# A change to a kernel

A Trainium2 kernel in Tile. Each change is traced through the code before it is run; then its result is given, and at the end why.

## The inputs

From the reference program:

~~~python
D_MODEL = 1024
BATCH = 1
SEQ = 256
DEPTH = 2
GRID_W = 64
CTX_LEN = 256
HEAD_DIM = 64
N_HEADS_TOTAL = D_MODEL // HEAD_DIM
A_HEADS = N_HEADS_TOTAL // 2
A_KV_HEADS = A_HEADS // 4
A_REP = A_HEADS // A_KV_HEADS
B_HEADS = N_HEADS_TOTAL // 4
C_HEADS = N_HEADS_TOTAL // 4
DIFF_DIM = HEAD_DIM // 2
WIN_H_MAX = 8
WIN_W = 16
Q_BLOCK = 128
FFN_DIM = ((8 * D_MODEL // 3 + 127) // 128) * 128
ROPE_THETA = 10000.0
EPS = 1e-6
IN_SIZES = (A_HEADS * HEAD_DIM, A_KV_HEADS * HEAD_DIM, A_KV_HEADS * HEAD_DIM,
            B_HEADS * HEAD_DIM, B_HEADS * HEAD_DIM, B_HEADS * HEAD_DIM,
            C_HEADS * HEAD_DIM, C_HEADS * HEAD_DIM, C_HEADS * HEAD_DIM)
IN_COLS = A_HEADS * HEAD_DIM + 2 * A_KV_HEADS * HEAD_DIM + 3 * B_HEADS * HEAD_DIM + 3 * C_HEADS * HEAD_DIM
N_META = 16
BLOCK = 128
N_PAD = BLOCK - N_META
FOX_HEADS = 8
FOX_HEAD_DIM = D_MODEL // 16
FOX_WIDTH = FOX_HEADS * FOX_HEAD_DIM
GLA_HEADS = 4
GLA_WIDTH = D_MODEL // 2
GLA_DK = GLA_DV // 2
def setup_inputs(seed=0):
    out = dict(first_inputs(seed))
    for name, value in second_inputs(seed + 1).items():
        if name != "x":
            out[name + "_2"] = value
    return out
def setup_inputs(seed=0):
    import zlib
    import numpy as np
    out = dict(_drawn_inputs(seed))
    spreads = {}
    factors = {'g_norm1': 8.0,
     'gq_a': 8.0,
     'gk_a': 8.0,
     'gq_b': 8.0,
     'gk_b': 8.0,
     'rpb_b': 8.0,
     'gq_c': 8.0,
     'gk_c': 8.0,
     'lambda_q1': 6.446,
     'lambda_k1': 5.477,
     'lambda_q2': 5.983,
     'lambda_k2': 3.208,
     'g_subln': 22.815,
     'g_norm2': 5.505,
     'conv_b': 5.971,
     'g_gla_out_2': 95.966,
     'g_post_ffn1_2': 24.032,
     'g_pre_ffn2_2': 22.549,
     'g_post_ffn2_2': 45.577,
     'w_alpha_up_2': 4.149,
     'b_alpha_2': 8.0,
     'b_f_2': 64.0,
     'g_pre_ffn1_2': 8.0,
     'g_pre_mix_2': 8.0,
     'g_post_mix_2': 26.657}
    for name, (base, spread) in spreads.items():
        noise = np.random.default_rng([zlib.crc32(name.encode()), seed]).standard_normal(out[name].shape)
        drawn = base * np.exp(spread * noise) if base else spread * noise
        out[name] = __import__('jax').numpy.asarray(drawn.astype(out[name].dtype))
    for name, factor in factors.items():
        out[name] = (out[name] * factor).astype(out[name].dtype)
    return out
~~~

## The kernel

This version passes the check below. Parts that the changes do not touch are left out, as marked.

~~~python
import math
from contextlib import ExitStack
import numpy as np
import concourse.bass as bass
import concourse.tile as tile
from concourse import mybir
F32 = mybir.dt.float32
F32R = mybir.dt.float32r
U8 = mybir.dt.uint8
AF = mybir.ActivationFunctionType
ALU = mybir.AluOpType
AX = mybir.AxisListType
P = 128
EPS = 1e-6
MASKED = -1.0e30
KC = 8
MM = 5
KD = 22
TX, TC, TM = 256, 256, 16
TH = TM + TX
_VEC = [
    ("b_ada", 48), ("g_norm1", 8), ("g_norm2", 8), ("conv_w0", 44), ("conv_w1", 44), ("conv_w2", 44),
    ("conv_b", 44), ("gq_a", 1), ("gk_a", 1), ("gq_b", 1), ("gk_b", 1), ("gq_c", 1), ("gk_c", 1),
    ("g_subln", 1), ("b_alpha", 2), ("b_f", 1), ("g_gla", 4), ("g_pre1", 8), ("g_post1", 8),
    ("g_prem", 8), ("g_postm", 8), ("g_pre2", 8), ("g_post2", 8),
]
_VOFF = {}
_n = 0
for _k, _w in _VEC:
    _VOFF[_k] = (_n, _w)
    _n += _w
NVEC = _n
_CON = [("ident", 128), ("ones", 128), ("ones128", 128), ("bd64", 128), ("bd32", 128), ("causal", 128)]
_COFF = {}
_n = 0
for _k, _w in _CON:
    _COFF[_k] = (_n, _w)
    _n += _w
NCON = _n
_CON1 = [("ca", 256), ("sa", 256), ("cc", 256), ("sc", 256), ("winmask", 64), ("rev", 128)]
_COFF1 = {}
_n = 0
for _k, _w in _CON1:
    _COFF1[_k] = (_n, _w)
    _n += _w
NCON1 = _n
IN1 = ("kc", "vc", "qc", "kc", "vc", "qc", "kb", "vb", "qb", "kb", "vb", "qb", "ka", "va", "qa", "qa", "qa", "qa")
LEVELS = (64, 32, 16, 8, 4, 2, 1)
def _constants():
    c, c1 = np.zeros((P, NCON), np.float32), np.zeros((P, NCON1), np.float32)
    def put(name, a):
        d, (o, w) = (c, _COFF[name]) if name in _COFF else (c1, _COFF1[name])
        d[:, o:o + w] = a
    i = np.arange(P)
    put("ident", np.eye(P))
    put("ones", np.full((P, P), 1.0 / 1024))
    put("ones128", np.full((P, P), 1.0 / 128))
    put("bd64", (i[:, None] // 64 == i[None, :] // 64) / 64.0)
    put("bd32", (i[:, None] // 32 == i[None, :] // 32) / 32.0)
    t = np.arange(TX)
    row, col = (t // 64).astype(np.float32), (t % 64).astype(np.float32)
    for nm, dim in (("a", 64), ("c", 32)):
        half = dim // 2
        inv = (np.float32(10000.0) ** (-np.arange(0, half, 2, dtype=np.float32) / np.float32(half))).astype(np.float32)
        ang = np.concatenate([row[:, None] * inv, col[:, None] * inv], -1).astype(np.float32)
        d = i % dim
        put("c" + nm, np.cos(ang).T[d // 2])
        put("s" + nm, np.sin(ang).T[d // 2] * np.where(d % 2 == 0, -1.0, 1.0)[:, None])
    qc = 63 - (i % 64)
    st = np.clip(qc - 8, 0, 48)
    kc = np.arange(64)
    put("winmask", np.where((kc[None] >= st[:, None]) & (kc[None] < st[:, None] + 16), 0.0, MASKED))
    put("causal", np.where(i[None, :] <= i[:, None], 0.0, MASKED))
    m = np.zeros((P, 8, P), np.float32)
    m[:, 0] = np.eye(P)
    s, q = i[:, None], i[None, :]
    for n, h in enumerate(LEVELS):
        m[:, n + 1] = (s // (2 * h) == q // (2 * h)) & (s // h % 2 == 0) & (q // h % 2 == 1)
    rev = np.zeros((P, P), np.float32)
    rev[i, (i // 64) * 64 + 63 - i % 64] = 1.0
    put("rev", rev)
    return c, c1, m.reshape(P, 8 * P)
def prep(v):
    f = lambda a: np.ascontiguousarray(a)
    d = {}
    def fm(a):
        n = a.shape[0]
        return a.reshape(n, KC, P).transpose(2, 1, 0)
# ... lines 89 to 94 left out
    d["w_ada"] = f(v["w_ada"])
    def tiles(w):
        l, k, m = w.shape
        return f(w.reshape(l, k // P, P, m // P, P).transpose(0, 3, 2, 1, 4).reshape(l, m // P, P, k))
    qa = np.concatenate([np.arange(64) + 64 * h for j in range(4) for h in (j, 4 + j)])
    w_in = v["w_in"]
    o = 512
    wk = {"ka": w_in[:, :, o:o + 128], "va": w_in[:, :, o + 128:o + 256]}
    o = 768
    for n in ("qb", "kb", "vb", "qc", "kc", "vc"):
        wk[n] = w_in[:, :, o:o + 256]
        o += 256
    wk["qa"] = w_in[:, :, :512][:, :, qa]
    parts = []
    for i, n in enumerate(IN1):
        j = IN1[:i].count(n)
        parts.append(wk[n][:, :, j * P:(j + 1) * P])
    d["w1_in"] = tiles(np.concatenate(parts, -1))
    d["w1_out"] = tiles(np.concatenate([v["w_out"][:, :512][:, qa], v["w_out"][:, 512:]], 1))
    d["w1_up"] = tiles(v["w_up"])
    d["w1_dn"] = tiles(v["w_down"])
    w = v["w_in_2"]
    c0 = np.cumsum([0, 512, 512, 512, 8, 256, 256, 512, 16, 512, 1024, 1024])
# ... lines 118 to 120 left out
    small[:, :, 32:48] = ga
    d["w2_in"] = tiles(np.concatenate([small, gq, gk, gv, fk, fv, fq, gr, ma, mb], -1))
    d["w2_fg"] = tiles(np.concatenate([v["w_fox_o_2"], v["w_gla_o_2"]], 1))
    d["w2_out"] = tiles(v["w_out_2"])
    for n in ("1", "2"):
        d["w2_up" + n] = tiles(v[f"w_ffn{n}_gu_2"])
        d["w2_dn" + n] = tiles(v[f"w_ffn{n}_down_2"])
    wal = np.zeros((2, 32, 256), np.float32)
    wal[:, :16] = v["w_alpha_up_2"]
    d["walpha"] = wal
    vec = np.zeros((2, P, NVEC), np.float32)
    def put(name, a):
        off, n = _VOFF[name]
        vec[:, :, off:off + n] = a.reshape(2, n, P).transpose(0, 2, 1)
# ... lines 135 to 142 left out
    for n in ("gq_c", "gk_c"):
        put(n, np.concatenate([v[n]] * 4, -1))
    put("g_subln", np.concatenate([v["g_subln"]] * 2, -1))
    put("b_alpha", v["b_alpha_2"])
    put("b_f", np.concatenate([v["b_f_2"], np.zeros((2, 120), np.float32)], -1))
# ... lines 148 to 151 left out
    d["vec"] = f(vec.transpose(1, 0, 2).reshape(P, 2 * NVEC))
    d["lamv"] = f(np.stack([v["lambda_q1"], v["lambda_k1"], v["lambda_q2"], v["lambda_k2"]], 1).reshape(1, 256))
    rp = np.zeros((2, 15, 4, 128), np.float32)
    rp[:, :, :, 48:79] = v["rpb_b"].transpose(0, 2, 1, 3)
# ... lines 156 to 158 left out
class Kern:
    def __init__(self, tc, ctx, A, out, dbg=None):
        self.tc, self.nc, self.A, self.out, self.dbg = tc, tc.nc, A, out, dbg or {}
        self.ctx = ctx
        self.pc = self.pool(ctx, "const", 1)
# ... lines 164 to 173 left out
    def pool(self, ctx, name, bufs, **k):
        return ctx.enter_context(self.tc.tile_pool(name=name, bufs=bufs, **k))
    def n(self, dt=F32, cols=512):
        return self.pool_n.tile([P, cols], dt, tag="n", name="n_t")
    def q(self, dt=F32, cols=2 * TH):
        return self.pool_q.tile([P, cols], dt, tag="q", name="q_t")
    def t(self, dt=F32, cols=544):
        return self.pool_t.tile([P, cols], dt, tag="t", name="t_t")
    def s(self, cols, dt=F32):
        return self.pool_s.tile([P, cols], dt, tag="s", name="s_t")
    def mmp(self):
        return self.ps_mm.tile([P, 512], F32, tag="mm", name="mm_t")
    def atp(self):
        return self.ps_at.tile([P, 512], F32, tag="at", name="at_t")
    def dump(self, name, ap):
        if name in self.dbg:
            self.nc.gpsimd.dma_start(self.dbg[name], ap)
    def vec(self, l, name, i=0, n=1):
        o, _ = _VOFF[name]
        o += l * NVEC + i
        return self.VEC[:, o:o + n]
    def con(self, name):
        if name in _COFF:
            o, w = _COFF[name]
            return self.CON[:, o:o + w]
        o, w = _COFF1[name]
        return self.CON1[:, o:o + w]
    def table(self, name):
        return self.tc.keep_in_program_order(self.nc.scalar.preload_act_table_set(name)).ins
    def table_exp(self):
        return self.table("natural_log_exp_and_others")
    def table_silu(self):
        return self.table("silu_and_others")
    def table_sigmoid(self):
        return self.table("sigmoid_and_others")
    def weight(self, ap):
        nc, k = self.nc, ap.shape[-1]
        raw = self.pool_w.tile([P, KC * P], F32, tag="raw", name="raw_t")
        hi = self.pool_w.tile([P, KC * P], F32R, tag="hi", name="hi_t")
        lo = self.pool_w.tile([P, KC * P], F32R, tag="lo", name="lo_t")
        nc.sync.dma_start(raw[:, :k], ap)
        nc.scalar.activation(hi[:, :k], raw[:, :k], AF.Copy)
        nc.vector.tensor_tensor(lo[:, :k], raw[:, :k], hi[:, :k].bitcast(F32), ALU.subtract)
        return hi, lo
    def mm1(self, ps, w, k, x, start, stop):
        (hi, lo), (xh, xl) = w, x
        wh, wl = hi[:, k * P:(k + 1) * P], lo[:, k * P:(k + 1) * P]
        self.nc.tensor.matmul(ps, wh, xh, start=start, stop=False)
        self.nc.tensor.matmul(ps, wh, xl, start=False, stop=False)
        self.last_mm = self.nc.tensor.matmul(ps, wl, xh, start=False, stop=stop).ins
    def mm(self, ps, w, xs, first=True, last=True, order=None):
        order = order or range(len(xs))
        for i, k in enumerate(order):
            self.mm1(ps, w, k, xs[k], first and i == 0, last and i == len(xs) - 1)
    def gemm(self, tiles, done, head=3, hook=None, order=None, fill=None, ws=None):
        order = order or range(KC)
        ws = ws or [self.weight(t[0]) for t in tiles[:head]]
        pss = [self.mmp()[:, :t[2]] for t in tiles[:head]]
        for i, k in enumerate(order):
            for w, ps, t in zip(ws, pss, tiles):
                self.mm1(ps, w, k, t[1][k], i == 0, i == KC - 1)
        if hook:
            hook()
        for i, ps in enumerate(pss):
            done(i, ps)
        for i, t in list(enumerate(tiles))[head:]:
            if i == head and self.behind:
                with self.tc.issue_after(self.behind[0]), self.tc.issue_after(self.behind[1]):
                    w = self.weight(t[0])
                self.behind = None
            else:
                w = self.weight(t[0])
            ps = self.mmp()[:, :t[2]]
            self.mm(ps, w, t[1], order=order)
            done(i, ps)
            if fill:
                fill()
    def split(self, src, hi, lo):
        self.nc.scalar.activation(hi, src, AF.Copy)
        self.nc.vector.tensor_tensor(lo, src, hi.bitcast(F32), ALU.subtract)
    def rsq(self, ms, n, first=None, then=None):
        nc = self.nc
# ... lines 256 to 259 left out
        nc.scalar.activation(l, y, AF.Square)
        if first is not None:
            nc.vector.tensor_tensor(first, first, y, ALU.mult)
        nc.vector.scalar_tensor_tensor(l, ms, EPS, l, ALU.add, ALU.mult)
        if first is not None:
            nc.vector.scalar_tensor_tensor(first, l, -3.0, first, ALU.add, ALU.mult)
            then()
# ... lines 267 to 270 left out
    def stat_new(self, n, eng=None):
        st = self.Stat()
        st.n, st.c, st.acc, st.eng = n, 0, None, eng or self.nc.gpsimd
        return st
    def stat_add(self, st, src, scale=1.0):
        nc, n = self.nc, st.n
        sq = self.t()[:, :n]
        nc.scalar.activation(sq, src, AF.Square, scale=scale)
        if st.c == 0:
            st.acc = sq
        elif st.c < KC - 1:
            st.eng.tensor_tensor(st.acc, st.acc, sq, ALU.add)
        else:
            st.last = sq
        st.c += 1
    def stat_end(self, st, *first):
        ms = self.atp()[:, :st.n]
        self.nc.tensor.matmul(ms, self.con("ones"), st.acc, start=True, stop=False)
        self.nc.tensor.matmul(ms, self.con("ones"), st.last, start=False, stop=True)
        return self.rsq(ms, st.n, *first)
    def evac(self, out, ps):
        self.flip ^= 1
        if self.flip:
            self.nc.scalar.activation(out, ps, AF.Copy)
        else:
            self.nc.vector.tensor_copy(out, ps)
    def ada(self):
        nc = self.nc
        for l, v in ((l, v) for l in range(2) for v in range(6)):
            ps = self.atp()[:, :256]
            for k in range(KC):
                w = self.pool_w.tile([P, KC * P], F32, tag="raw", name="raw_t")
                nc.sync.dma_start(w, self.A["w_ada"][l, k * P:(k + 1) * P, v * 1024:(v + 1) * 1024])
                wv = w.rearrange("p (b g j) -> p g b j", b=8, g=4)
                for g in range(4):
                    self.last_ada = nc.tensor.matmul(ps[32 * g:32 * g + 32], self.CS[:, k, :], wv[:, g], start=k == 0,
                                                     stop=k == KC - 1).ins
                if k < KC - 1:
                    yield
            e, tr = self.t()[:, :256], self.t()[:, :256]
            nc.scalar.activation(e, ps, AF.Copy)
            nc.vector.transpose(tr, e)
            o, _ = _VOFF["b_ada"]
            o += l * NVEC + v * KC
            nc.vector.tensor_tensor(self.MOD[l][:, v * KC:(v + 1) * KC], tr.rearrange("p (b i) -> p b i", i=32)[:, :, 0:2],
                                    self.VEC[:, o:o + KC].unsqueeze(2).to_broadcast([P, KC, 2]), ALU.add)
            if v == 1:
                self.G1[l] = self.mod_gain(l, 1, "g_norm1")
            elif v == 4:
                self.G2[l] = self.mod_gain(l, 4, "g_norm2")
            self.known = 6 * l + v
            yield
    def ada_step(self, l, v):
        if self.known < 6 * l + v:
            next(self.mods)
    def ada_upto(self, l, v):
        while self.known < 6 * l + v:
            next(self.mods)
    def fill(self, l):
        if next(self.project, None) is None:
            self.ada_step(l, 4)
    def mod(self, l, v, c, part):
        return self.MOD[l][:, v * KC + c, part:part + 1]
    def mod_gain(self, l, v, name):
        nc = self.nc
        g = self.s(KC)
        a = self.p1.tile([P, KC, 2], F32, name=f"gain_{name}_{l}")
        nc.vector.tensor_scalar(g, self.vec(l, name, 0, KC), -0.5, None, ALU.mult)
        nc.vector.scalar_tensor_tensor(a, self.MOD[l][:, v * KC:(v + 1) * KC], 1.0,
                                       g.unsqueeze(2).to_broadcast([P, KC, 2]), ALU.add, ALU.mult)
        return a
    def modulate(self, l, v, gain, streams, zs, n, xn=None):
        nc = self.nc
        xs = []
        for c in range(KC):
            hi, lo = self.n(F32R), self.n(F32R)
            if xn:
                t = self.t()[:, :512]
                for part, _ in streams:
                    u = slice(part * 256, (part + 1) * 256)
                    g, sh = gain[:, c, part:part + 1], self.mod(l, v, c, part)
                    nc.scalar.activation(hi[:, u], xn[c][:, u], AF.Identity, scale=g, bias=sh)
                    nc.vector.tensor_scalar(t[:, u], xn[c][:, u], g, sh, ALU.mult, ALU.add)
                nc.vector.tensor_tensor(lo, t, hi.bitcast(F32), ALU.subtract)
                xs.append((hi, lo))
                continue
            for part, src in streams:
                t = self.t()[:, :256]
                nc.vector.scalar_tensor_tensor(t, src[c], gain[:, c, part:part + 1], zs[part], ALU.mult, ALU.mult)
                sh = self.mod(l, v, c, part)
                h = hi[:, part * 256:(part + 1) * 256]
                nc.scalar.activation(h, t, AF.Identity, bias=sh)
                nc.vector.scalar_tensor_tensor(lo[:, part * 256:(part + 1) * 256], t, sh, h.bitcast(F32), ALU.add, ALU.subtract)
            xs.append((hi[:, :n], lo[:, :n]))
        return xs
    def qk(self, ps, n, gain, bd, rope):
# ... lines 367 to 370 left out
        ms = self.atp()[:, :n]
        nc.tensor.matmul(ms, self.con(bd), sq, start=True, stop=True)
        z = self.rsq(ms, n)
        nc.vector.tensor_tensor(o[:, :n], o[:, :n], z, ALU.mult)
# ... lines 375 to 381 left out
    def values(self, ps, n=512):
        nc = self.nc
        e = self.t()[:, :n]
        nc.scalar.activation(e, ps, AF.Copy)
        tp = self.atp()
        for i in range(n // P):
            nc.tensor.transpose(tp[:, i * P:(i + 1) * P], e[:, i * P:(i + 1) * P], self.con("ident"))
        o = self.q()
        self.evac(o[:, :n], tp[:, :n])
        return o
    def soft(self, sp, nseg, nk):
        nc = self.nc
        pm = self.t()
        m, sm = self.s(nseg), self.s(nseg)
        nc.vector.tensor_reduce(m, sp.rearrange("p (s k) -> p s k", s=nseg), AX.X, ALU.max, negate=True)
        for i in range(nseg):
            nc.scalar.activation(pm[:, i * nk:(i + 1) * nk], sp[:, i * nk:(i + 1) * nk], AF.Exp, bias=m[:, i:i + 1],
                                 accum_out=sm[:, i:i + 1])
        return pm, sm
    def weigh(self, sps, nseg, nk, lam):
        nc = self.nc
        pm, sm = self.soft(sps[0], nseg, nk)
        nc.vector.reciprocal(sm, sm)
        for i in range(nseg):
            u = slice(i * nk, (i + 1) * nk)
            nc.scalar.activation(pm[:, u], pm[:, u], AF.Copy, scale=sm[:, i:i + 1])
        if len(sps) == 2:
            pm1, sm1 = self.soft(sps[1], nseg, nk)
            nc.vector.reciprocal(sm1, sm1)
            nc.vector.tensor_scalar(sm1, sm1, lam, None, ALU.mult)
            for i in range(nseg):
                u = slice(i * nk, (i + 1) * nk)
                nc.vector.scalar_tensor_tensor(pm[:, u], pm1[:, u], sm1[:, i:i + 1], pm[:, u], ALU.mult, ALU.add)
        return pm
    def stack(self, o, n, keys):
        nc = self.nc
        st = [self.q(F32R)[:, :n] for _ in range(2)]
        kl = [self.q(F32R)[:, :n] for _ in range(2)] if keys else None
        for hh in range(2):
            r, x = slice(64 * hh, 64 * hh + 64), slice(64 - 64 * hh, 128 - 64 * hh)
            nc.scalar.activation(st[hh][r], o[r, :n], AF.Copy)
            if keys:
                nc.scalar.activation(st[hh][x], o[r, :n], AF.Copy)
            nc.vector.tensor_tensor(kl[hh][r] if keys else st[hh][x], o[r, :n], st[hh][r].bitcast(F32), ALU.subtract)
            if keys:
                nc.scalar.activation(kl[hh][x], kl[hh][r].bitcast(F32), AF.Copy)
        return (st, kl) if keys else st
    def attend(self, l, kind, q, k, v, with_ctx, bias=None, lam=None):
        nc = self.nc
        ident = self.con("ident")
        pts = []
        def scores(sp, hh, i, qs, ks, last):
            if kind == "c":
                p0 = 64 * hh + 32 * i
                nc.tensor.matmul(sp, q[p0:p0 + 32, qs], k[p0:p0 + 32, ks], start=True, stop=last)
                return
            st, kl = k
            nc.tensor.matmul(sp, q[hh][:, qs], st[hh][:, ks], start=True, stop=False)
            nc.tensor.matmul(sp, q[hh][:, qs], kl[hh][:, ks], start=False, stop=last)
        for hh in range(2):
            maps = range(2 if kind == "c" else 1)
            px = [self.n().rearrange("p (k t) -> p k t", k=2) for _ in range(2)]
            for qi in range(2):
                sps = []
                for i in maps:
                    sp = self.mmp()
                    scores(sp, hh, i, slice(qi * P, (qi + 1) * P), slice(0, 512), bias is None)
                    if bias is not None:
                        for rr in range(2):
                            nc.tensor.matmul(sp[:, rr * P:(rr + 1) * P], self.con("rev"), bias(qi, rr, hh), start=False,
                                             stop=rr == 1)
                    sps.append(sp)
                pm = self.weigh(sps, 1, 512, lam)
                self.fill(l)
                tp = self.atp()
                for kc in range(4):
                    nc.tensor.transpose(tp[:, kc * P:(kc + 1) * P], pm[:, kc * P:(kc + 1) * P], ident)
                tv = tp.rearrange("p (k t) -> p k t", k=4)
                for i in range(2):
                    nc.vector.tensor_copy(px[i][:, :, qi * P:(qi + 1) * P], tv[:, 2 * i:2 * i + 2])
            pcx = None
            if with_ctx:
                sps = []
                for i in maps:
                    sp = self.mmp()
                    for qi in range(2):
                        scores(sp[:, qi * 256:(qi + 1) * 256], hh, i, slice(256 + qi * P, 256 + (qi + 1) * P),
                               slice(256, 512), True)
                    sps.append(sp)
                pm = self.weigh(sps, 2, 256, lam)
                self.fill(l)
                tp = self.atp()
                for kc in range(2):
                    for qi in range(2):
                        nc.tensor.transpose(tp[:, kc * 256 + qi * P:kc * 256 + (qi + 1) * P],
                                            pm[:, qi * 256 + kc * P:qi * 256 + (kc + 1) * P], ident)
                pcx = self.n()
                nc.vector.tensor_copy(pcx, tp)
            pts.append((px, pcx))
        po = self.atp()
        for kc in range(4):
            for hh, (px, pcx) in enumerate(pts):
                r0 = 64 * hh
                vv = v[:, kc * P + r0:kc * P + r0 + 64]
                nc.tensor.matmul(po[r0:r0 + 64, :256], vv, px[kc // 2][:, kc % 2], start=kc == 0,
                                 stop=kc == 3 and not with_ctx)
        if with_ctx:
            for kc in range(2):
                for hh, (px, pcx) in enumerate(pts):
                    r0 = 64 * hh
                    vv = v[:, (2 + kc) * P + r0:(2 + kc) * P + r0 + 64]
                    nc.tensor.matmul(po[r0:r0 + 64, 256:512], vv, pcx[:, kc * 256:(kc + 1) * 256], start=False, stop=kc == 1)
        return po[:, :512 if with_ctx else 256]
    def subln(self, po, n, gain):
        nc = self.nc
        sq, o = self.t()[:, :n], self.t()[:, :n]
        nc.scalar.activation(sq, po, AF.Square)
        nc.scalar.activation(o, po, AF.Copy, scale=gain)
        ms = self.atp()[:, :n]
        nc.tensor.matmul(ms, self.con("bd64"), sq, start=True, stop=True)
        z = self.rsq(ms, n)
        nc.vector.tensor_tensor(o, o, z, ALU.mult)
        return o
    def parts(self, src):
        n = src.shape[-1]
        hi, lo = self.n(F32R), self.n(F32R)
        self.split(src, hi[:, :n], lo[:, :n])
        return hi[:, :n], lo[:, :n]
    def first_layer(self, l):
        nc, A = self.nc, self.A
        wc = l == 0
        li = 0.8 - 0.6 * math.exp(-0.3 * l)
        nq = 512 if wc else 256
        X = [self.H[:, c, TM:TH] for c in range(KC)]
        C = [self.C[:, c, :] for c in range(KC)]
        both = ((0, X), (1, C))
        zs, head = None, self.head
        if not wc:
            head = [self.weight(A["w1_in"][l, j]) for j in range(3)]
            zs = [self.stat_end(s) for s in self.st]
            for _ in range(6):
                self.ada_step(l, 4)
        xs = self.modulate(l, 0, self.G1[l], both, zs, 512, self.xn if wc else None)
        cut = {n: [(h[:, :n], o[:, :n]) for h, o in xs] for n in (256, 512)}
        gains = {}
        for nm, sc in (("gq_a", 0.125), ("gk_a", 1.0), ("gq_b", 0.125), ("gk_b", 1.0), ("gq_c", 32 ** -0.5),
                       ("gk_c", 1.0), ("g_subln", 1.0 - li)):
            g = self.p1.tile([P, 1], F32, name=f"{nm}_{l}")
            nc.vector.tensor_scalar(g, self.vec(l, nm), -0.5 * sc, None, ALU.mult)
            gains[nm] = g
        lv = self.LAM[:, l * 128:(l + 1) * 128].rearrange("p (a b d) -> p a b d", a=2, b=2)
        pr, sm = self.t()[:, :64], self.s(2)
        nc.vector.tensor_tensor(pr.rearrange("p (a d) -> p a d", a=2), lv[:, :, 0], lv[:, :, 1], ALU.mult)
        nc.vector.tensor_reduce(sm, pr.rearrange("p (a d) -> p a d", a=2), AX.X, ALU.add)
        nc.scalar.activation(sm, sm, AF.Exp)
        lam = self.p1.tile([P, 1], F32, name=f"lam_{l}")
        nc.vector.tensor_tensor(lam, sm[:, 1:2], sm[:, 0:1], ALU.subtract)
        nc.vector.tensor_scalar(lam, lam, -li, None, ALU.add)
        T = {nm: [] for nm in IN1}
        def done(i, ps):
            nm = IN1[i]
            if nm[0] == "v":
                T[nm].append(self.values(ps))
            else:
                kd = nm[1]
                T[nm].append(self.qk(ps, ps.shape[-1], gains[f"g{nm[0]}_{kd}"], "bd32" if kd == "c" else "bd64",
                                     None if kd == "b" else kd))
        ns = [nq if nm[0] == "q" else 512 for nm in IN1]
        tiles = [(A["w1_in"][l, i], cut[n], n) for i, n in enumerate(ns)]
        self.gemm(tiles[:6], done, ws=head)
        def project():
            for i in range(6, len(tiles)):
                w, xx, n = tiles[i]
                w = self.weight(w)
                ps = self.mmp()[:, :n]
                self.mm(ps, w, xx)
                done(i, ps)
                yield True
        self.project = project()
        def get(nm, j):
            while len(T[nm]) <= j:
                next(self.project)
            return T[nm][j]
        hb = {}
        for qi in range(2):
            for rr in range(2):
                b = self.n()
                for rl in range(2):
                    r = 2 * qi + rl
                    src = bass.AP(A["rpb"].tensor, (l * 15 + 2 * rr - r + 7) * 512, [[1, 64], [128, 8], [1, 64]])
                    self.tc.keep_in_program_order(
                        nc.gpsimd.dma_start(b[64 * rl:64 * rl + 64, :].rearrange("p (x c) -> p x c", c=64), src))
                bv = b.rearrange("p (x c) -> p x c", c=64)
                nc.gpsimd.tensor_tensor(bv, bv, self.con("winmask").unsqueeze(1).to_broadcast([P, 8, 64]), ALU.add)
                hb[qi, rr] = b.rearrange("p (r h c) -> p r h c", r=2, h=4)
        O = [None] * 8
        order = []
        for j in range(2):
            po = self.attend(l, "c", get("qc", j), get("kc", j), get("vc", j), wc, lam=lam)
            O[6 + j] = self.parts(self.subln(po, nq, gains["g_subln"]))
            order.append(6 + j)
        for j in range(2):
            O[4 + j] = self.parts(self.attend(l, "b", self.stack(get("qb", j), nq, False), self.stack(get("kb", j), 512, True),
                                              get("vb", j), wc, bias=lambda qi, rr, hh, j=j: hb[qi, rr][:, :, 2 * j + hh, :]))
            order.append(4 + j)
        ka = self.stack(get("ka", 0), 512, True)
        for j in range(4):
            O[j] = self.parts(self.attend(l, "a", self.stack(get("qa", j), nq, False), ka, get("va", 0), wc))
            order.append(j)
        for _ in self.project:
            pass
        self.ada_upto(l, 4)
        st2 = [self.stat_new(256) for _ in range(2)]
        streams = both if wc else both[:1]
        def done(m, ps):
            for part, src in streams:
                nc.vector.scalar_tensor_tensor(src[m], ps[:, part * 256:(part + 1) * 256], self.mod(l, 2, m, part), src[m],
                                               ALU.mult, ALU.add)
                self.stat_add(st2[part], src[m])
        self.gemm([(A["w1_out"][l, m], O, nq) for m in range(KC)], done, order=order)
        self.dump(f"xm{l}", self.H[:, :, TM:TH])
        jj = [j + KD * h for j in range(KD) for h in range(2)]
        head = [self.weight(A["w1_up"][l, j]) for j in jj[:3]]
        zs = {part: self.stat_end(st2[part]) for part, _ in streams}
        for _ in range(6):
            self.ada_step(l, 5)
        xs = self.modulate(l, 3, self.G2[l], streams, zs, nq)
        self.table_silu()
        seg = lambda a: a.rearrange("p (s t) -> p s t", t=256)
        hid, raws = [], []
        def conv(jj, ps):
            u = self.t()[:, :nq]
            nc.scalar.activation(u, ps, AF.Identity, scale=self.vec(l, "conv_w1", jj), bias=self.vec(l, "conv_b", jj))
            uv, pv = seg(u), seg(ps)
            nc.vector.scalar_tensor_tensor(uv[:, :, 1:], pv[:, :, :255], self.vec(l, "conv_w0", jj), uv[:, :, 1:],
                                           ALU.mult, ALU.add)
            nc.vector.scalar_tensor_tensor(uv[:, :, :255], pv[:, :, 1:], self.vec(l, "conv_w2", jj), uv[:, :, :255],
                                           ALU.mult, ALU.add)
            return u
        def hidden(i, ps):
            j = i // 2
            raws.append(conv(j + KD * (i % 2), ps))
            if i % 2 == 0:
                return
            g, u = raws.pop(), raws.pop()
            nc.scalar.activation(g, g, AF.Silu)
            nc.gpsimd.tensor_tensor(u, u, g, ALU.mult)
            hid.append(self.hid(j, u, nq))
            if j == 7:
                self.ada_upto(l, 5)
            if wc and j in (8, 15):
                down((j - 8, j) if j == 8 else (8, 15), j)
        def down(rng, upto):
            a, b = rng
            last = b == KD
            for m in range(KC):
                ps = self.mmp()[:, :nq]
                cuts = [(a, b)] if wc else [(0, 8), (8, 15), (15, 22)]
                for x, y in cuts:
                    w = self.weight(A["w1_dn"][l, m][:, x * P:y * P])
                    self.mm(ps, w, hid[x:y], first=x == a, last=y == b)
                for part, src in streams:
                    nc.vector.scalar_tensor_tensor(src[m], ps[:, part * 256:(part + 1) * 256], self.mod(l, 5, m, part),
                                                   src[m], ALU.mult, ALU.add)
                    if last and wc:
                        self.stat_add(self.st[part], src[m])
                if last and not wc:
                    self.pre_chunk(m)
        self.st = [self.stat_new(256) for _ in range(2)]
        if not wc:
            self.pre_new(self.vec(0, "g_pre1", 0, KC))
        self.gemm([(A["w1_up"][l, j], xs, nq) for j in jj], hidden, fill=lambda: self.ada_step(*((1, 1) if wc else (1, 5))), ws=head)
        self.table_exp()
        down((15, KD) if wc else (0, KD), KD)
        self.dump(f"x{l}", self.H[:, :, TM:TH])
    def hid(self, j, u, n):
        if n > TH:
            hi, lo = self.q(F32R)[:, :n], self.q(F32R)[:, :n]
        elif j < 18:
            t = self.q(F32R)
            hi, lo = t[:, :n], t[:, TH:TH + n]
        else:
            hi, lo = self.n(F32R)[:, :n], self.n(F32R)[:, :n]
        self.split(u, hi, lo)
        return hi, lo
    def start(self):
        nc, A = self.nc, self.A
        pc = self.pc
        self.CON = pc.tile([P, NCON], F32, name="CON")
        self.VEC = pc.tile([P, 2 * NVEC], F32, name="VEC")
        self.H = pc.tile([P, KC, TH], F32, name="H")
        self.eps = pc.tile([P, 1], F32, name="eps")
        nc.vector.memset(self.eps, EPS)
    def first(self, ctx):
        nc, A = self.nc, self.A
        p1 = self.p1 = self.pool(ctx, "first", 1)
        self.CON1 = p1.tile([P, NCON1], F32, name="CON1")
        self.LAM = p1.tile([P, 256], F32, name="LAM")
        self.C = p1.tile([P, KC, TC], F32, name="C")
        self.MOD = [p1.tile([P, 48, 2], F32, name=f"MOD{l}") for l in range(2)]
        self.CS = p1.tile([P, KC, 32], F32, name="CS")
        cs = self.t()[:, :KC * 32]
        nc.sync.dma_start(cs, A["ccT"].rearrange("p c i -> p (c i)"))
        nc.sync.dma_start(self.H, A["hT"])
        nc.sync.dma_start(self.C, A["cT"])
        nc.sync.dma_start(self.CON, A["con"])
        nc.sync.dma_start(self.VEC, A["vec"])
        nc.scalar.activation(self.CS.rearrange("p c i -> p (c i)"), cs, AF.Silu)
        self.table_exp()
# ... lines 691 to 696 left out
        for i in range(16):
            next(self.mods)
            if i == 7:
                with self.tc.issue_after(self.last_ada):
# ... lines 701 to 705 left out
        self.head = [self.weight(A["w1_in"][0, j]) for j in range(3)]
        nc.sync.dma_start(self.CON1, A["con1"])
        nc.sync.dma_start(self.LAM, bass.AP(A["lamv"].tensor, 0, [[0, P], [1, 256]]))
        self.first_layer(0)
        self.first_layer(1)
    def pre_new(self, gain):
        self.xs, self.gain, self.pst = [], gain, self.stat_new(TH)
    def pre_chunk(self, c):
        nc = self.nc
        hi, lo = self.n(F32R, TH), self.n(F32R, TH)
        g = self.gain[:, c:c + 1]
        x = self.H[:, c, :]
        ins = nc.scalar.activation(hi, x, AF.Copy, scale=g).ins
        nc.vector.scalar_tensor_tensor(lo, x, g, hi.bitcast(F32), ALU.mult, ALU.subtract)
        self.stat_add(self.pst, x)
        self.xs.append((hi, lo))
        return ins
    def post(self, c0, ygs, stat, gain):
        nc = self.nc
        if gain is not None:
            self.pre_new(gain)
        xs = [self.H[:, m, c0:] for m in range(KC)]
        def then():
            nc.vector.tensor_tensor(xs[0], xs[0], ygs[0], ALU.add)
            if gain is not None:
                self.pre_chunk(0)
        z = self.stat_end(stat, ygs[0], then)
        for m in range(KC):
            if m:
                eng = nc.gpsimd if gain is None and m in (1, 4) else nc.vector
                eng.tensor_tensor(ygs[m], ygs[m], z, ALU.mult)
                add = eng.tensor_tensor(xs[m], xs[m], ygs[m], ALU.add)
                if gain is not None:
                    hi = self.pre_chunk(m)
                if gain is not None and m == 3:
                    self.behind = hi, add.ins
            if gain is None:
                nc.sync.dma_start(self.out[:, m, :], self.H[:, m, TM:])
    def ffn2(self, l, which, c0, gain):
        nc, A = self.nc, self.A
# ... lines 746 to 748 left out
        def hook():
            z.append(self.stat_end(self.pst)[:, c0:])
            self.table_silu()
        def done(i, ps):
            u = self.t()[:, :n]
            nc.vector.tensor_tensor(u, ps, z[0], ALU.mult)
            pend.append(u)
            if i % 2 == 0:
                return
            u, g = pend.pop(), pend.pop()
            nc.scalar.activation(g, g, AF.Silu, scale=-0.5)
            nc.gpsimd.tensor_tensor(u, u, g, ALU.mult)
            hid.append(self.hid(i // 2, u, n))
# ... lines 762 to 768 left out
        for m in range(KC):
            ps = self.mmp()[:, :n]
            for a, b in ((0, 8), (8, 15), (15, 22)):
                w = self.weight(A[f"w2_dn{which}"][l, m][:, a * P:b * P])
                self.mm(ps, w, hid[a:b], first=a == 0, last=b == KD)
            yg = self.n()[:, :n]
            self.stat_add(st, ps, scale=0.5)
            nc.scalar.activation(yg, ps, AF.Copy, scale=gp[:, m:m + 1])
            ygs.append(yg)
        self.post(c0, ygs, st, gain)
    def logsig(self, out, src, bias, np_=P, n=TH):
        nc = self.nc
        e = self.t()[:np_, :n]
        nc.scalar.activation(e, src, AF.Abs, bias=bias)
        nc.scalar.activation(e, e, AF.Exp, scale=-1.0)
        nc.scalar.activation(e, e, AF.Ln, bias=1.0)
        nc.vector.tensor_scalar(out, src, bias, 0.0, ALU.add, ALU.min)
        nc.vector.tensor_tensor(out, out, e, ALU.subtract)
    def mixer(self, l, c0, gain):
# ... lines 788 to 793 left out
        def pair():
            t = self.q()
            return [t[:, :TH], t[:, TH:2 * TH]]
        small, cb = self.q(), pair()
        gq, gk = pair(), pair()
        gv = self.p2.tile([P, 3, 512], F32, name=f"gv_{l}", tag="gv")
        fv = self.p2.tile([P, 3, 512], F32, name=f"fv_{l}", tag="fv")
        rb = self.p2.tile([P, 8, 144], F32, name=f"rb_{l}", tag="rb")
        fk, fq = [self.n(F32, TH) for _ in range(4)], [self.n(F32, TH) for _ in range(4)]
        b1, b2, b0 = [], [], []
        def put(out, ps, scale, a):
            nc.vector.scalar_tensor_tensor(out[:, a:], ps, -0.5 * scale, z[0][:, a:], ALU.mult, ALU.mult)
        def vals(dst, j, ps):
            e = self.t()[:, :TH]
            put(e, ps, 1.0, 0)
            tp = self.atp()
            nc.tensor.transpose(tp[:TM, 0:P], e[:, :TM], ident)
            for i in range(2):
                nc.tensor.transpose(tp[:, P * (i + 1):P * (i + 2)], e[:, TM + i * P:TM + (i + 1) * P], ident)
            nc.scalar.activation(dst[:TM, 0, j * P:(j + 1) * P], tp[:TM, 0:P], AF.Copy)
            nc.vector.tensor_copy(dst[:, 1:3, j * P:(j + 1) * P], tp[:, P:3 * P].rearrange("p (i f) -> p i f", i=2))
        def forget():
# ... lines 816 to 819 left out
            scr = self.pd.tile([8, TH], F32, name=f"cum_{l}")
# ... lines 821 to 836 left out
        def decay():
            for i in range(2):
                ps = self.atp()[:, :TH]
                nc.tensor.matmul(ps, self.WAL[32:64, l, i * P:(i + 1) * P], small[32:64, :TH], start=True, stop=True)
                la = self.t()[:, :TH]
                self.logsig(la, ps, self.vec(l, "b_alpha", i))
                for a, b in ((0, 16), (16, 144), (144, 272)):
                    nc.vector.tensor_tensor_scan(cb[i][:, a:b], self.ONE[:, a:b], la[:, a:b], 0.0, ALU.mult, ALU.add)
        def done(i, ps):
            if i == 0:
                put(small[:, :TH], ps, 1.0, 0)
            elif i < 3:
                put(gq[i - 1], ps, 0.125, 0)
            elif i < 5:
                put(gk[i - 3], ps, 1.0, 0)
            elif i < 9:
                vals(gv, i - 5, ps)
            elif i < 13:
                put(fk[i - 9], ps, 1.0, 0)
            elif i < 17:
                vals(fv, i - 13, ps)
            else:
                put(fq[i - 17], ps, 0.125, c0)
            if i == 4:
                decay()
            elif i == 6:
                forget()
        cols = [0] * 17 + [c0] * 4
        self.gemm([(A["w2_in"][l, i], cut[a], TH - a) for i, a in enumerate(cols)], done,
                  hook=lambda: z.append(self.stat_end(self.pst)))
        gates = {"gr": [], "ma": [], "mb": []}
        def gate():
            i = sum(map(len, gates.values()))
            nm = "gr" if i < 4 else "ma" if i < 12 else "mb"
            if i == 20:
                return
            if i % 2 == 0:
                spare.extend(pair())
            gates[nm].append(spare.pop(0))
            w = self.weight(A["w2_in"][l, 21 + i])
            ps = self.mmp()[:, :n]
            self.mm(ps, w, cut[c0])
            put(gates[nm][-1], ps, 1.0, c0)
        spare, og, of = [], [], []
        for i, _ in enumerate(self.gla(l, gq, gk, gv, cb, c0, og)):
            if i not in (3, 5, 7):
                gate()
# ... lines 884 to 891 left out
        with self.tc.issue_after(load):
            for j in range(4):
# ... lines 894 to 898 left out
                hi, lo = self.n(F32R, TH)[:, :n], self.n(F32R, TH)[:, :n]
                self.split(o, hi, lo)
                xg.append((hi, lo))
        def merge(m):
            with self.tc.issue_after(load):
                for nm in ("ma", "mb"):
                    g = gates[nm][m][:, c0:]
                    nc.scalar.activation(g, g, AF.Sigmoid)
        merge(0)
        ys = []
        for m in range(KC):
            if m + 1 < KC:
                merge(m + 1)
            hi, lo = ws[m] if m < 2 else self.weight(A["w2_fg"][l, m])
            y = []
            for i, (xx, nm) in enumerate(((of, "ma"), (xg, "mb"))):
                ps = self.mmp()[:, :n]
                self.mm(ps, (hi[:, i * 512:], lo[:, i * 512:]), xx)
# ... lines 917 to 920 left out
            hi, lo = self.n(F32R, TH)[:, :n], self.n(F32R, TH)[:, :n]
            self.split(y[0], hi, lo)
            ys.append((hi, lo))
        self.table_exp()
# ... lines 925 to 928 left out
        def done(m, ps):
            yg = self.n()[:, :n]
            self.stat_add(st, ps)
            nc.scalar.activation(yg, ps, AF.Copy, scale=gp[:, m:m + 1])
            ygs.append(yg)
        self.gemm([(A["w2_out"][l, m], ys, n) for m in range(KC)], done)
        self.post(c0, ygs, st, gain)
    def gla(self, l, gq, gk, gv, cb, c0, outs):
# ... lines 937 to 946 left out
        lm = self.LM
        for lev, h in enumerate((0,) + LEVELS):
            lo = 0 if h <= 8 and c0 == 0 else TM
            ws = []
            for i in range(2):
# ... lines 952 to 966 left out
            for c in range(2):
                for i in range(2):
                    kk, qq = ws[i]
                    a = TM + c * P
                    for r in range(2):
# ... lines 972 to 988 left out
        qs, ks, q2 = [], [], []
# ... lines 990 to 1110 left out
    def second(self, ctx):
        nc, A = self.nc, self.A
        p2 = self.p2 = self.pool(ctx, "second", 1)
        one = p2.tile([P, 1], F32, name="ONE")
        nc.vector.memset(one, 1.0)
        self.ONE = one.to_broadcast([P, TH])
        self.WAL = p2.tile([P, 2, 256], F32, name="WAL")
        nc.scalar.dma_start(self.WAL[32:64], A["walpha"].rearrange("l k m -> k l m"))
        self.LM = p2.tile([P, 8 * P], U8, name="LM")
# ... lines 1120 to 1131 left out
def build(tc, A, out, dbg=None):
    with ExitStack() as ctx:
        k = Kern(tc, ctx, A, out, dbg)
        k.start()
        with ExitStack() as c1:
            k.first(c1)
        with ExitStack() as c2:
            k.second(c2)
_INS = ["hT", "cT", "ccT", "w_ada", "w1_in", "w1_out", "w1_up", "w1_dn", "w2_in", "w2_fg", "w2_out", "w2_up1", "w2_dn1",
        "w2_up2", "w2_dn2", "walpha", "vec", "lamv", "rpb", "con", "con1", "lmask"]
def kernel(**inputs):
# ... lines 1143 to 1146 left out
    A = {}
    for name in _INS:
        a = arrays[name]
        A[name] = nc.dram_tensor(f"in_{name}_dram", a.shape, mybir.dt.from_np(a.dtype), kind="ExternalInput").ap()
    out = nc.dram_tensor("out_0_dram", (P, KC, TX), F32, kind="ExternalOutput").ap()
# ... lines 1152 to 1157 left out
~~~

## The check

Each version is built for the chip and then run in the instruction-level simulator with its race detector on. The run must end, and the outputs must be finite and agree with the reference within bounds. A version can fail by a data race, a semaphore race, a deadlock, NaN or inf, wrong values, a read of memory that it has not written, or a refusal by the build. The simulator fills memory that was never written with NaN and refuses most reads of bytes that still belong to an earlier tile. Tile gives a tile its slot at its first write; tiles of one tag take their slots in the order in which the code first writes them, while other ready work may be reordered; a deadlock over slots is found when the kernel is built.

## Change 1, to the kernel above

~~~diff
--- before.py
+++ after.py
@@ -44,7 +44,7 @@
     _COFF1[_k] = (_n, _w)
     _n += _w
 NCON1 = _n
-IN1 = ("kc", "vc", "qc", "kc", "vc", "qc", "kb", "vb", "qb", "kb", "vb", "qb", "ka", "va", "qa", "qa", "qa", "qa")
+IN1 = ("ka", "va", "qa", "qa", "qa", "qa", "kb", "vb", "qb", "kb", "vb", "qb", "kc", "vc", "qc", "kc", "vc", "qc")
 LEVELS = (64, 32, 16, 8, 4, 2, 1)
 def _constants():
     c, c1 = np.zeros((P, NCON), np.float32), np.zeros((P, NCON1), np.float32)
@@ -426,14 +426,24 @@
             if keys:
                 nc.scalar.activation(kl[hh][x], kl[hh][r].bitcast(F32), AF.Copy)
         return (st, kl) if keys else st
+    def quarters(self, o, n, keys):
+        nc = self.nc
+        hi, lo = self.q(F32R)[:, :n], self.q(F32R)[:, :n]
+        self.split(o[:, :n], hi, lo)
+        res = []
+        for m in range(4):
+            t = self.q(F32R)[:, :n]
+            for b, src in enumerate((hi, lo, hi, lo) if keys else (hi, hi, lo, lo)):
+                nc.sync.dma_start(t[32 * b:32 * b + 32].bitcast(F32), src[32 * m:32 * m + 32].bitcast(F32))
+            res.append(t)
+        return res
     def attend(self, l, kind, q, k, v, with_ctx, bias=None, lam=None):
         nc = self.nc
         ident = self.con("ident")
         pts = []
         def scores(sp, hh, i, qs, ks, last):
             if kind == "c":
-                p0 = 64 * hh + 32 * i
-                nc.tensor.matmul(sp, q[p0:p0 + 32, qs], k[p0:p0 + 32, ks], start=True, stop=last)
+                nc.tensor.matmul(sp, q[2 * hh + i][:, qs], k[2 * hh + i][:, ks], start=True, stop=last)
                 return
             st, kl = k
             nc.tensor.matmul(sp, q[hh][:, qs], st[hh][:, ks], start=True, stop=False)
@@ -576,18 +586,19 @@
                 hb[qi, rr] = b.rearrange("p (r h c) -> p r h c", r=2, h=4)
         O = [None] * 8
         order = []
-        for j in range(2):
-            po = self.attend(l, "c", get("qc", j), get("kc", j), get("vc", j), wc, lam=lam)
-            O[6 + j] = self.parts(self.subln(po, nq, gains["g_subln"]))
-            order.append(6 + j)
+        ka = self.stack(get("ka", 0), 512, True)
+        for j in range(4):
+            O[j] = self.parts(self.attend(l, "a", self.stack(get("qa", j), nq, False), ka, get("va", 0), wc))
+            order.append(j)
         for j in range(2):
             O[4 + j] = self.parts(self.attend(l, "b", self.stack(get("qb", j), nq, False), self.stack(get("kb", j), 512, True),
                                               get("vb", j), wc, bias=lambda qi, rr, hh, j=j: hb[qi, rr][:, :, 2 * j + hh, :]))
             order.append(4 + j)
-        ka = self.stack(get("ka", 0), 512, True)
-        for j in range(4):
-            O[j] = self.parts(self.attend(l, "a", self.stack(get("qa", j), nq, False), ka, get("va", 0), wc))
-            order.append(j)
+        for j in range(2):
+            kk, qq = self.quarters(get("kc", j), 512, True), self.quarters(get("qc", j), nq, False)
+            po = self.attend(l, "c", qq, kk, get("vc", j), wc, lam=lam)
+            O[6 + j] = self.parts(self.subln(po, nq, gains["g_subln"]))
+            order.append(6 + j)
         for _ in self.project:
             pass
         self.ada_upto(l, 4)
~~~

### Trace

1. Hunks in order.
 - `IN1` goes from c,b,a to a,b,c. `prep` and `first_layer` both read this tuple. It touches the order of `q()` tiles made by the projections.
 - New `quarters`: q-tag tiles `hi`, `lo` and four `t` per call, with 16 sync-queue DMAs of [32, n].
 - `scores` for kind "c": a K=32 F32 matmul at `p0` becomes a K=128 F32R matmul over `q[2*hh+i]`, `k[2*hh+i]`.
 - The attention loops run a, b, c; `order` fills as 0..3, 4, 5, 6, 7.

2. Do weights and names still agree? `prep` builds `w1_in` with `for i, n in enumerate(IN1)` and `j = IN1[:i].count(n)`. `done(i, ps)` uses `nm = IN1[i]`, and `ns` takes its width from `nm[0]`. Index 0 is ka (512), 1 is va (512), 2 is qa (nq). `self.head` loads tiles 0..2, the same three. All uses derive from one tuple, so the mapping closes.

3. Is the quarter arithmetic right? For m = 0, rows 0..31 of kc hold head 0, map 0; m = 1 holds map 1; m = 2 and 3 belong to hh = 1. Thus `2*hh+i` equals old `p0/32`. Keys are stacked hi,lo,hi,lo and queries hi,hi,lo,lo. The K=128 sum is qh·kh + qh·kl + ql·kh + ql·kl, which is the full product. For b = 0..3 the DMAs write partitions 0..127, all n columns. With l = 1, queries have n = 256 and `qs` reaches 256; keys have 512. Every byte read is written.

4. Is the DMA legal? Both sides are bitcast to F32, so there is no cast, which the Trainium skill reserves for the GpSimd queue. Source and destination are SBUF slices whose dim 0 is the partition. The source holds values rounded by `split`. The destination handle is F32R while its writer is seen as F32; the Trainium skill does not say whether a builder checks for this. The matmul depends on DMA completion, which Tile tracks through the tile accesses. No missing wait is visible.

5. PSUM: `sp` is still one mm bank. With `with_ctx`, two `start=True, stop=True` matmuls use columns 0..255 and 256..511. The second clears the written-bits of a finished group whose data stays. Two maps still take two mm tiles. No change in bank demand.

6. Does `order` suit `w1_out`? `O[0..3]` are heads a, `O[4..5]` b, `O[6..7]` c, as before. `self.mm` indexes `xs[k]` by `order`, so only the summation order moves.

7. n-tag demand: during layer 0's second `attend`, xs holds 16, `hb` 4, the finished `O` pair 2, `px` 4 and `pcx` up to 2. This is 28 in both orders. In layer 1 the third `attend` has 16+4+4+4 = 28 in both orders. Later, b under the new order has 8 to 10 `O` parts, 4 `hb`, 6 for px/pcx, below 28. Closed.

8. q-tag demand, old order, layer 0. `values` makes a `q()` tile; the `qk` allocation is left out, but its `o` persists in `T` and is presumed to be one q tile. After the gemm there are 6. Attend c0 makes six fills, one projection each, and frees kc0, qc0, vc0, leaving 9. Attend c1 adds six and leaves 12. The first b stack adds 2 and frees qb0 (13), then adds 4 before kb0 is freed: 17. Layer 0's `hid` has two q tiles per j, and `down` comes after j = 8 is stored: 18. So the old first-layer peak is 18.

9. q-tag demand, new order, layer 0. After the gemm: ka, va, qa0..3 = 6. `stack(ka)` leaves 5+4 = 9, and those four tiles live through all four a attends. `stack(qa0)` gives 9+2-1 = 10. Six fills bring kb,vb,qb,kb,vb,qb; the query stack is freed after its last scores, leaving 14. `stack(qa1)`: 15. Six fills bring kc,vc,qc,kc,vc,qc, leaving 19: va, qa2, qa3, four key tiles, twelve projections. `stack(qa2)` needs two tiles while qa2 is still read for hh = 1: 21. Afterwards 20 stay through attend a2.

10. Can the excess simply wait? None of the twelve b/c projections is consumed until attends b and c, which follow a2 and a3 in the code. Stack tiles for qa2 carry the same tag and must be first written after the projections. If slots number fewer than 20, a slot for a late projection or for this stack waits on readers of tiles such as kb0, va or ka's stack. Those readers need later q-tag tiles. That is a cycle, not a delay.

11. Layer 1: four fills per attend. After a0: 12; after a1: 15; during a2 up to 19, then 18; `stack(qa3)` touches 20. It is again above 18.

12. How many slots has tag q? `__init__` is partly left out and sets it. The printed `hid` says `elif j < 18` uses q, with the remaining four in n. In layer 1 and `ffn2` all 22 hidden chunks are live until `down`, so q holds exactly 18 there and the spill suggests its limit. This is evidence, not proof; 21 slots would clear step 9.

13. The c phase itself is light: 6 left, kk takes 2 then 4 with kc0 freed (11), then 9; qq peaks at 14. Its sync DMAs wait on `split`, and all projections are done by then, so no weight load queued behind them feeds them.

14. Weighing. Arithmetic, coverage and PSUM close. The F32-viewed DMA into an F32R matmul operand is a small build risk. The leading risk is slot demand on q rising from 18 to 21 by keeping ka's stack and twelve early projections together. With a pool sized near 18, the forecast is a deadlock over slots found at the build; a roomier pool would let it pass.

Verdict before the run: it deadlocks (chance of passing: 36 in 100).

### Result

The version deadlocked.

~~~text
DeadlockException: Deadlock detected!
Tile q_t_1481 (needed by I-1483, InstActivation from kernel.py::370) is waiting for a slot of tag 'q' of pool 'heads' (bufs=18); all of that tag's slots are held by q_t_1014, q_t_1069, q_t_1156, q_t_1229, q_t_1284, q_t_1353, q_t_1426, q_t_510, q_t_613, q_t_663, q_t_697, q_t_698, q_t_699, q_t_700, q_t_759, q_t_827, q_t_882, q_t_946.
Tile raw_t_1908 (needed by I-1909, InstDMACopy from kernel.py::303) is waiting for a slot of tag 'raw' of pool 'weights' (bufs=4); all of that tag's slots are held by raw_t_1771, raw_t_1796, raw_t_1819, raw_t_1846.
If the tiles on a line above must be live at the same time, raise bufs= for their tag or give some of them another tag.
  line 1163, in kernel: with tile.TileContext(nc) as tc:
~~~

## Trying a fix

Steps 9 and 10 found this: all 18 slots of q are held, ka's stack being q_t_697 to q_t_700, and q_t_1481 is the nineteenth, the twelfth projection. A repair must delay projections; moving hb lets xs stay in tag n meanwhile.

~~~diff
--- before.py
+++ after.py
@@ -562,4 +562,6 @@
         def project():
             for i in range(6, len(tiles)):
+                if wc or i % 3 == 0:
+                    yield True
                 w, xx, n = tiles[i]
                 w = self.weight(w)
@@ -573,4 +575,10 @@
                 next(self.project)
             return T[nm][j]
+        O = [None] * 8
+        order = []
+        ka = self.stack(get("ka", 0), 512, True)
+        for j in range(4):
+            O[j] = self.parts(self.attend(l, "a", self.stack(get("qa", j), nq, False), ka, get("va", 0), wc))
+            order.append(j)
         hb = {}
         for qi in range(2):
@@ -585,10 +593,4 @@
                 nc.gpsimd.tensor_tensor(bv, bv, self.con("winmask").unsqueeze(1).to_broadcast([P, 8, 64]), ALU.add)
                 hb[qi, rr] = b.rearrange("p (r h c) -> p r h c", r=2, h=4)
-        O = [None] * 8
-        order = []
-        ka = self.stack(get("ka", 0), 512, True)
-        for j in range(4):
-            O[j] = self.parts(self.attend(l, "a", self.stack(get("qa", j), nq, False), ka, get("va", 0), wc))
-            order.append(j)
         for j in range(2):
             O[4 + j] = self.parts(self.attend(l, "b", self.stack(get("qb", j), nq, False), self.stack(get("kb", j), 512, True),
~~~

Three projections now fall in each a attend of either layer. Before the last scores, q holds va, six stack tiles and eleven projections: exactly 18; the twelfth follows those scores. The first b stack peaks at 17. In n, a3 peaks at 27, below the earlier 28, because hb comes later. Remaining risks are the zero margin in q and the F32-viewed DMAs feeding F32R matmuls, which a later stage of the build could refuse. Chance of passing: 77 in 100.

The patched version passed the check.

The run confirms that the patched version clears the build and the check; it was not run on a chip. The patch cures the fault: in code order attention now peaks at 17 `q` tiles, and the layer's 18 comes from `hid`, as before the change. The count "exactly 18" before the last scores is three too high, and the "zero margin" for attention falls with it: the first query tile of a3 and, of ka's stack, `st[0]` and `kl[0]` are last read by the `hh = 0` scores, before the eleventh projection, so va, three stack tiles and eleven projections are live, which is 15. "Must delay projections" is too strong: separate slots for the stack tiles would also do. It gives up some early projections, idle `fill` calls run nothing, and the `hb` loads start later. Neither hunk was tested alone.

## Why change 1 failed

Tiles of one tag are first written in code order, so a tile never gets its slot if every holder's last reader needs a later tile of that tag; the check's text gives the order. Before the change c was projected and read first, and ka's stack was made last, so early projections were freed: attention peaked at 17, and the layer's 18 came from `hid`.

On a chip. The build stops while the instructions are being ordered, so no program exists and nothing reaches a chip.

The trace in hindsight. The forecast was right. Step 9 decided it: its count "leaving 19" already exceeds the slots, before any stack for qa2.

Step 9 is false in "20 stay through attend a2": the first query tile is last read in the hh = 0 context scores, so 19 stay after that. In code order `stack` holds both its tiles while qa2 is still read, so 21 tiles are live at that point, as step 9 counts.

Step 7 is one too high for layer 0: in code order the twelfth projection, the last reader of `xs`, comes before the second `pcx`, so that attend peaks at 27. Its 28 for layer 1 stands.

Step 11 is false in "up to 19": in code order the first query tile is last read before the second fill and the other before the fourth, so a2 in layer 1 peaks at 18. Its 20 at `stack(qa3)` stands.

Step 12 inferred the slot count from `j < 18`, with `__init__` left out; the message confirms 18. Step 8 presumed one `q` tile per `qk`; the held tiles fit that. The F32R DMA doubt of step 4 is settled for this check by the patched version, which keeps `quarters`.

To carry over. When a reorder moves consumers behind work that interleaves a producer generator, recount the live tiles of the shared tag wherever a new one is first written, at each fill and at each stack, with long-lived tiles such as the stacked keys included, against the tag's slots.
